# A change to a kernel

A Trainium2 kernel in raw Bass. Each change is traced through the code before it is run; then its result is given, and at the end why.

## The inputs

From the reference program:

~~~python
D_MODEL = 1024
BATCH = 1
SEQ = 512
DEPTH = 2
N_MIXERS = 2
N_NSA_LAYERS = (DEPTH + N_MIXERS - 1) // N_MIXERS
N_SSD_LAYERS = DEPTH // N_MIXERS
NSA_HEADS = 16
NSA_HEAD_DIM = 64
NSA_KV_GROUPS = 4
NSA_HEADS_PER_GROUP = NSA_HEADS // NSA_KV_GROUPS
COMP_BLOCK = 32
COMP_STRIDE = 16
COMP_HIDDEN = 256
SEL_BLOCK = 64
N_SELECT = 16
N_LOCAL_BLOCKS = 2
WINDOW = 512
N_BRANCHES = 3
WIN_Q_BLOCK = 128
SEL_Q_BLOCK = 16
NSA_Q_DIM = NSA_HEADS * NSA_HEAD_DIM
NSA_KV_DIM = NSA_KV_GROUPS * NSA_HEAD_DIM
NSA_PROJ_DIM = NSA_Q_DIM + 2 * N_BRANCHES * NSA_KV_DIM + NSA_HEADS * N_BRANCHES
SSD_EXPAND = 2
SSD_D_INNER = SSD_EXPAND * D_MODEL
SSD_HEAD_DIM = 64
SSD_HEADS = SSD_D_INNER // SSD_HEAD_DIM
SSD_GROUPS = 4
SSD_STATE = 128
SSD_CONV = 4
SSD_CHUNK = 128
SSD_CONV_DIM = SSD_D_INNER + 2 * SSD_GROUPS * SSD_STATE
SSD_PROJ_DIM = SSD_D_INNER + SSD_CONV_DIM + SSD_HEADS
FFN_HIDDEN = 2816
FFN_CONV = 3
RMS_EPS = 1e-6
NEG_INF = -1e30
SEL_FORCE = 1e9
DEPTH_2 = 1
CHUNK = 64
def setup_inputs(seed=0):
    out = dict(first_inputs(seed))
    for name, value in second_inputs(seed + 1).items():
        if name != "x":
            out[name + "_2"] = value
    return out
def setup_inputs(seed=0):
    import zlib
    import numpy as np
    out = dict(_drawn_inputs(seed))
    spreads = {}
    factors = {'ssd_conv_b': 3.601, 'ssd_d': 3.685, 'ada_b_2': 3.679, 'norm_gains_2': 8.0}
    for name, (base, spread) in spreads.items():
        noise = np.random.default_rng([zlib.crc32(name.encode()), seed]).standard_normal(out[name].shape)
        drawn = base * np.exp(spread * noise) if base else spread * noise
        out[name] = __import__('jax').numpy.asarray(drawn.astype(out[name].dtype))
    for name, factor in factors.items():
        out[name] = (out[name] * factor).astype(out[name].dtype)
    return out
~~~

## The kernel

This version passes the check below. Parts that the changes do not touch are left out, as marked.

~~~python
from contextlib import ExitStack
import numpy as np
import concourse.bass as bass
from concourse import mybir
F32 = mybir.dt.float32
F32R = mybir.dt.float32r
ALU = mybir.AluOpType
ACT = mybir.ActivationFunctionType
AX = mybir.AxisListType
P = 128
S = 512
NT = S // P
D = 1024
KD = D // P
# ... lines 15 to 17 left out
HD = 64
NQ = 8
NC = (S - 32) // 16 + 1
SH = 32
# ... lines 22 to 25 left out
QSCALE = HD ** -0.5
ADA_SLICE = 768
# ... lines 28 to 33 left out
START, COUNT, BLOCKS, PER_TILE, DRAM_AT = {}, {}, {}, {}, {}
# ... lines 35 to 49 left out
XT = {}
_n = 0
for _name, _k in OPERANDS:
    XT[_name] = _n
    _n += _k
EV, MV = {}, {}
_n = 0
for _name, _k in [("NSA_IN", 17), ("UP1", 44), ("SSD_IN", 41), ("UP2", 44), ("CONV_IN", 24), ("UP3", 44)]:
    EV[_name] = _n
# ... lines 59 to 61 left out
    MV[_name] = _n
# ... lines 63 to 73 left out
class Chain:
    def __init__(self, eng, sem):
        self.eng, self.sem, self.n, self.off = eng, sem, 0, 0
    def __call__(self, ins):
        ins.then_inc(self.sem, 1)
        self.n += 1
        return self.n + self.off
    def wait(self, value=None):
        self.eng.wait_ge(self.sem, self.n + self.off if value is None else value)
def static(i):
    return isinstance(i, int)
def walk(eng, n, step, chain=None, per=0):
# ... lines 86 to 88 left out
    if groups > 2:
        before = chain.n if chain else 0
        with eng.Fori(1, groups - 1) as i:
            if chain:
                chain.off = (i - 1) * per
            for c in range(4):
                step(c, i)
        if chain:
            assert chain.n - before == per, (chain.n - before, per)
            chain.n = before + per * (groups - 2)
            chain.off = 0
    for c in range(4 * (groups - 1), n):
        step(c, 0)
def ssd_walk(eng, step, zone, chain=None, per_conv=0, per_z=0):
    for c in range(4):
        step(c, 0)
    for is_z, (a, b), per in ((False, (1, 6), per_conv), (True, (6, 10), per_z)):
        zone["z"] = is_z
        before = chain.n if chain else 0
        with eng.Fori(a, b) as i:
            if chain:
                chain.off = (i - a) * per
            for c in range(4):
                step(c, i)
        if chain:
            assert chain.n - before == per, (chain.n - before, per)
# ... lines 115 to 120 stand in the diff
            return ctx.enter_context(nc.semaphore(name))
        base = [16512]
        def sb(name, shape, dt=F32, at=None):
            size = 4 * int(np.prod(shape[1:]))
            size = (size + 31) // 32 * 32
            if at is None:
                at = base[0]
                base[0] += size
            assert at + size <= 229344, (name, at + size)
            t = nc.alloc_sbuf_tensor_at(name, shape, dt, offset=at)
            ends[name] = at + size
            return t
# ... lines 133 to 142 left out
        ident = sb("ident", [P, P])
        ones = sb("ones", [P, P])
# ... lines 145 to 148 left out
        mod = sb("mod", [P, 48])
# ... lines 150 to 153 left out
        def at(kb):
            return arena + int(kb * 1024)
        xhi = sb("xhi", [P, KD, S], F32R, at(0))
        xlo = sb("xlo", [P, KD, S], F32R, at(16))
        m_x = sb("m_x", [P, KD, S], F32, at(0))
        hid_hi = sb("hid_hi", [P, KF, S], F32R, at(32))
        hid_lo = sb("hid_lo", [P, KF, S], F32R, at(76))
        UP = 516
        upad = sb("upad", [P, 2, UP], F32, at(120))
        sg = sb("sg", [P, S], F32, at(124.125))
        hid = sb("hid", [P, S], F32, at(126.125))
        qkv = sb("qkv", [P, 16, S], F32, at(32))
        m_alt = sb("m_alt", [P, KD, S], F32, at(32))
        vtok = sb("vtok", [P, NT, S], F32, at(64))
# ... lines 168 to 186 stand in the diff
        cv = sb("cv", [P, CH, S], F32, at(32))
        zb = sb("zb", [P, NZ, S], F32, at(80))
        yhi = sb("yhi", [P, NZ, S], F32R, at(48))
        ylo = sb("ylo", [P, NZ, S], F32R, at(16))
        xdt = sb("xdt", [P, SH, HD], F32, at(0))
        xdec = sb("xdec", [P, SH, HD], F32, at(8))
        state = sb("state", [P, SH, HD], F32, at(16))
        btok = sb("btok", [P, 4, P], F32, at(24))
# ... lines 195 to 212 left out
        bank = [ctx.enter_context(nc.psum_tensor(f"bank{k}", [P, 512], F32)) for k in range(8)]
# ... lines 214 to 217 left out
        s_carry = [sem(f"waits_taken_{e}") for e in ("sp", "dve", "pool")]
# ... lines 219 to 221 left out
        s_ev = sem("in_tiles_taken")
        s_m = sem("out_tiles_taken")
        s_xh = sem("operand_hi_made")
        s_xt = sem("operand_lo_made")
# ... lines 226 to 249 left out
        s_kv = sem("compressed_kept")
        s_qst = sem("q_staged")
        s_S = sem("scores_made")
        s_sc = sem("scores_masked")
        s_nb = sem("negative_max_made")
        s_e = sem("exps_made")
        s_P = sem("probs_scaled")
        s_T = sem("probs_turned")
# ... lines 258 to 263 stand in the diff
        s_csil = sem("c_silu")
        s_cacc = sem("conv_sums_made")
        s_cv = sem("conv_silu_made")
        s_dt = sem("dt_steps")
        s_dta = sem("dt_act_steps")
        s_dtp = sem("dt_turned")
        s_dtk = sem("dt_kept")
        s_xtp = sem("x_turned")
# ... lines 272 to 290 left out
        def col(name, k=0, rows=P):
            c = COL[name] + k
            return par[0:rows, c:c + 1]
# ... lines 294 to 297 left out
        def _(sp):
# ... lines 299 to 302 left out
            def load(name, c, i):
                g = START[name] + c
                nb = BLOCKS[name]
                if g >= 4 or not static(i):
                    sp.wait_ge(s_raw[g % 4], 16 * (g // 4) + 16 * i)
                    if not static(i):
                        sp.sem_inc(s_carry[0], 1)
                    sp.wait_ge(s_lo, g - 3 + 4 * i)
                    if not static(i):
                        sp.sem_inc(s_carry[0], 1)
# ... lines 313 to 318 left out
        def _(pool):
# ... lines 320 to 352 left out
            before = chain.n
            per = 2 * KD - 1
            with pool.Fori(0, ADA_SLICES) as s:
# ... lines 356 to 359 left out
                for k in range(KD):
                    pool.wait_ge(s_ada_w[k % 2], 16 * (k // 2 + 1) + 16 * (KD // 2) * s)
                    pool.sem_inc(s_carry[2], 1)
# ... lines 363 to 365 left out
                    else:
# ... lines 367 to 372 left out
                        else:
                            ins.then_inc(s_ada, 1)
                            pool.wait_ge(s_ada, s + 1)
                            pool.sem_inc(s_carry[2], 1)
# ... lines 377 to 380 left out
                pool.wait_ge(s_adap, s + 1)
# ... lines 382 to 421 left out
        def _(pe):
            def stats_a(q):
# ... lines 424 to 426 left out
                for t in range(NT):
                    mm = pe.matmul(stat_ps[:, t:t + 1], ssum[:, t * P:(t + 1) * P], ones[:, 0:1],
                                   start=True, stop=True)
                mm.then_inc(s_stat, 1)
            def stats_b(q):
# ... lines 432 to 434 left out
                pe.matmul(bc_ps[:, :], ones[:, :], tmp[:, 0, :], start=True, stop=True).then_inc(s_bc, 1)
            def gemm(name, hi, lo, taken, taken_at, q=None, panels=None, others=()):
                st, nb, per = START[name], BLOCKS[name], PER_TILE[name]
                n = panels or COUNT[name]
                nbank = 4 if per == 1 else 2
                for s_, v in others:
                    pe.wait_ge(s_, v)
                def weights(c, i):
                    pe.wait_ge(s_lo, st + c + 1 + 4 * i)
                def bank_free(c, i):
                    t = c // per
                    if not static(i) or t >= nbank:
                        pe.wait_ge(taken, taken_at + t - nbank + 1 + (4 // per) * i)
                def block_of(c, kb, bk):
                    w = (st + c) % 2
                    k = kb + nb * (c % per)
                    first, last = k == 0, k == nb * per - 1
                    cols = slice(kb * P, (kb + 1) * P)
                    pe.matmul(bk, whi[w][:, cols], hi[:, k, :], start=first, stop=False)
                    pe.matmul(bk, whi[w][:, cols], lo[:, k, :], start=False, stop=False)
                    return pe.matmul(bk, wlo[w][:, cols], hi[:, k, :], start=False, stop=last)
                def step(c, i):
                    bk = psum_ap((c // per) % nbank)
                    if c in (0, 1) and static(i) and per == 1:
                        if c == 0:
                            weights(1, 0)
                            for kb in range(nb):
                                pe.wait_ge(s_xt, XT[name] + kb + 1)
                                for cc_ in (0, 1):
                                    mm = block_of(cc_, kb, psum_ap(cc_))
                                    if kb == nb - 1:
                                        mm.then_inc(s_pe, 1)
                            if q is not None:
                                stats_a(q)
                        return
                    weights(c, i)
                    if c % per == 0:
                        bank_free(c, i)
                    for kb in range(nb):
                        if static(i) and c < per:
                            pe.wait_ge(s_xt, XT[name] + kb + nb * c + 1)
                        mm = block_of(c, kb, bk)
                    mm.then_inc(s_pe, 1)
                    if static(i) and c == 2 and q is not None:
                        stats_b(q)
                walk(pe, n, step)
# ... lines 481 to 484 left out
            for c in range(17, 21):
                pe.wait_ge(s_lo, START["NSA_IN"] + c + 1)
                w = (START["NSA_IN"] + c) % 2
                for kk in range(2):
                    k = 2 * (c - 17) + kk
                    cols = slice(kk * S, (kk + 1) * S)
                    for t in range(NT):
                        tk = slice(t * P, (t + 1) * P)
                        bk = bank[4 + t][:, :]
                        pe.matmul(bk, xhi[:, k, tk], whi[w][:, cols], start=k == 0, stop=False)
                        pe.matmul(bk, xhi[:, k, tk], wlo[w][:, cols], start=False, stop=False)
                        mm = pe.matmul(bk, xlo[:, k, tk], whi[w][:, cols], start=False, stop=k == KD - 1)
                mm.then_inc(s_pe, 1)
            pe.wait_ge(s_gate, 1)
            pe.wait_ge(s_ev, 17)
            for t in range(NT):
                mm = pe.transpose(bank[1][:, t * 48:(t + 1) * 48], gt[:, t * P:(t + 1) * P], ident[0:48, 0:48])
            mm.then_inc(s_gtp, 1)
            for kv in range(2):
# ... lines 504 to 507 left out
                for hh in range(2):
                    for m in range(16):
                        mm = pe.matmul(bank[0][:, hh * P:hh * P + 4 * NC], w1st[:, m, hh * P:(hh + 1) * P],
                                       flat[:, m, :, :].rearrange("p g c -> p (g c)"), start=m == 0, stop=m == 15)
                mm.then_inc(s_cm, 1)
                pe.wait_ge(s_gelu, kv + 1)
                w2 = par[:, COL["w2"] + kv * P:COL["w2"] + (kv + 1) * P].rearrange("p (a d) -> p a d", a=2)
                for g in range(4):
                    cs = slice(g * NC, (g + 1) * NC)
                    for hh in range(2):
                        if kv == 0:
                            o = bank[2][(g % 2) * HD:(g % 2 + 1) * HD, (g // 2) * NC:(g // 2 + 1) * NC]
                            mm = pe.matmul(o, w2[:, hh, :], hg[:, hh, cs], start=hh == 0, stop=hh == 1)
                        else:
                            o = bank[3][0:NC, g * HD:(g + 1) * HD]
                            mm = pe.matmul(o, hg[:, hh, cs], w2[:, hh, :], start=hh == 0, stop=hh == 1)
                mm.then_inc(s_cm, 1)
# ... lines 525 to 584 stand in the diff
            gemm("DOWN1", hid_hi, hid_lo, s_m, MV["DOWN1"], others=[(s_ev, EV["SSD_IN"])])
            stats_a(Q_F1_POST)
            stats_b(Q_F1_POST)
            gemm("SSD_IN", xhi, xlo, s_ev, EV["SSD_IN"], Q_SSD_PRE, others=[(s_m, 16)])
            pe.wait_ge(s_dt, 8)
            pe.wait_ge(s_rb, Q_SSD_PRE + 1)
            for t in range(NT):
                for r in range(2):
                    mm = pe.transpose(bank[5][:, (2 * t + r) * SH:(2 * t + r + 1) * SH],
                                      dtt[:, r, t * P:(t + 1) * P], ident[0:SH, 0:SH])
            mm.then_inc(s_dtp, 1)
            pe.wait_ge(s_const, 2)
            pe.wait_ge(s_cv, 40)
            pe.wait_ge(s_ev, EV["UP2"])
            for c in range(NT):
                tok = slice(c * P, (c + 1) * P)
# ... lines 601 to 605 left out
                for k in range(4):
                    for r in range(4):
                        mm = pe.transpose(bank[k][:, r * P:(r + 1) * P], cv[:, 8 + 4 * k + r, tok], ident[:, :])
                    mm.then_inc(s_xtp, 1)
                if c:
                    pe.wait_ge(s_bt, c)
                if c < NT - 1:
                    for g in range(4):
                        mm = pe.transpose(bank[4][:, g * P:(g + 1) * P], cv[:, g, tok], ident[:, :])
                    mm.then_inc(s_xtp, 1)
# ... lines 616 to 618 left out
                pe.matmul(bank[5][:, SH:2 * SH], ones[:, :], dta, start=True, stop=True).then_inc(s_ac, 1)
                pe.wait_ge(s_xd, 4 * (c + 1))
                for g in range(4):
                    G = 4 * c + g
# ... lines 623 to 626 left out
                    for v in range(2):
                        U = 2 * G + v
                        if U >= 2:
                            pe.wait_ge(s_ein, U - 1)
                        if c and U - 8 >= 2:
                            pe.wait_ge(s_xe, U - 8 - 1)
                        for k in range(4):
                            hd = 8 * g + 4 * v + k
                            mm = pe.matmul(bank[v][:, k * P:(k + 1) * P],
                                           dtk[:, c, 1, hd:hd + 1].to_broadcast([P, P]), usum[:, :],
                                           start=True, stop=True)
                        mm.then_inc(s_lb, 1)
# ... lines 639 to 641 left out
                    for v in range(2):
                        U = 2 * G + v
                        pe.wait_ge(s_w, U + 1)
                        if c:
                            pe.wait_ge(s_cx, U - 8 + 1)
                            pe.wait_ge(s_stk, 4 * (c - 1) + g + 1)
                        for k in range(4):
                            hd = 8 * g + 4 * v + k
                            o = bank[yb][(hd % 2) * HD:(hd % 2 + 1) * HD, (hd // 2 % 4) * P:(hd // 2 % 4 + 1) * P]
                            mm = pe.matmul(o, xdt[:, hd, :], ebuf[:, v, k * P:(k + 1) * P],
                                           start=True, stop=c == 0, skip_group_check=True)
                            if c:
                                mm = pe.matmul(o, state[:, hd, :], xbuf[:, v, k * P:(k + 1) * P],
                                               start=False, stop=True, skip_group_check=True)
                        mm.then_inc(s_y, 1)
# ... lines 657 to 688 left out
        def _(act):
            chain = Chain(act, s_act)
            def weight_hi(g, i):
# ... lines 692 to 697 left out
                act.activation(whi[g % 2][:, 0:n], raw[g % 4][:, 0:n], ACT.Copy).then_inc(s_hi, 1)
# ... lines 699 to 701 left out
            def stats_keep(q):
                act.wait_ge(s_bc, q + 1)
                act.activation(rstd_b[:, :], bc_ps[:, :], ACT.Copy).then_inc(s_rb, 1)
# ... lines 705 to 724 left out
            def project_out(name, m):
                st, per = START[name], PER_TILE[name]
                def step(c, i):
                    weight_hi(st + c + 2, i)
                    if c % per == per - 1:
                        t = c // per
                        act.wait_ge(s_pe, st + c + 1 + 4 * i)
                        act.activation(m[:, t + (4 // per) * i, :], psum_ap(t % (4 if per == 1 else 2)), ACT.Copy)\
                            .then_inc(s_m, 1)
                walk(act, COUNT[name], step)
            def operands(name, gain, updated):
                for j in range(KD):
                    if updated is not None:
                        act.wait_ge(s_h, updated + j + 1)
                    act.activation(xhi[:, j, :], h[:, j, :], ACT.Copy, scale=gain(j)).then_inc(s_xh, 1)
                    square(h[:, j, :], j, KD)
            def ffn_post(gates_before, hidden_before):
                def post(c, i):
# ... lines 743 to 746 left out
                    else:
                        act.wait_ge(s_hid, hidden_before + t + 1)
                        act.activation(hid_hi[:, c // 2 + 2 * i, :], hid[:, :], ACT.Copy).then_inc(s_xh, 1)
# ... lines 750 to 757 left out
            act.activation(csil[:, 0:1], csil[:, 0:1], ACT.Copy).then_inc(s_csil, 1)
            def nsa_post(c, i):
                if static(i) and c == 16:
                    act.wait_ge(s_ev, 12)
                    act.dma_start(swp[0:HD, :, :], qkv[HD:P, 8:12, :]).then_inc(s_swp, 16)
                    act.dma_start(swp[HD:P, :, :], qkv[0:HD, 8:12, :]).then_inc(s_swp, 16)
                    act.dma_start(w1st[:, :, :], w_cmp[0]).then_inc(s_w1, 16)
                if static(i) and c == 16:
                    act.wait_ge(s_ev, 17)
                    chain(act.activation(gt[:, :], gt[:, :], ACT.Sigmoid))
                    chain.wait()
                    act.activation(gt[0:1, 0:1], gt[0:1, 0:1], ACT.Copy).then_inc(s_gate, 1)
            project_in("NSA_IN", nsa_post, Q_NSA_PRE)
            for kv in range(2):
                act.wait_ge(s_cm, 2 * kv + 1)
                if kv == 0:
                    act.dma_start(w1st[:, :, :], w_cmp[1]).then_inc(s_w1, 16)
                else:
                    act.wait_ge(s_cm, 2)
# ... lines 777 to 809 stand in the diff
            operands("UP1", lambda j: col("gains", 16 + j), 0)
            project_in("UP1", ffn_post(0, 0), Q_F1_PRE)
            project_out("DOWN1", m_x)
            stats_root(Q_F1_POST)
            stats_keep(Q_F1_POST)
            operands("SSD_IN", lambda j: col("gains", 32 + j), 8)
            def ssd_post(c, i):
                if c < 40:
# ... lines 818 to 823 left out
            def ssd_step(c, i):
                weight_hi(st + c + 2, i)
                if static(i) and c == 0:
                    stats_root(Q_SSD_PRE)
                    return
                if static(i) and c == 1:
# ... lines 830 to 836 left out
            act.activation(dw[:, 1, :], dw[:, 1, :], ACT.Exp, scale=-1.0).then_inc(s_dta, 1)
            act.activation(hpar[:, 2:3], hpar[:, 1:2], ACT.Exp).then_inc(s_dta, 1)
            act.wait_ge(s_dt, 2)
            act.activation(dw[:, 3, :], dw[:, 2, :], ACT.Ln).then_inc(s_dta, 1)
            for c in range(NT):
# ... lines 842 to 850 left out
                act.activation(acs[:, 1:3, :], acs[:, 1:3, :], ACT.Exp).then_inc(s_dec, 1)
                for g in range(4):
                    G = 4 * c + g
# ... lines 854 to 856 left out
                    act.activation(cbuf[:, :], bank[6][:, 0:P], ACT.Copy).then_inc(s_cbk, 1)
                    for v in range(2):
                        U = 2 * G + v
                        if c:
                            act.wait_ge(s_ein, U + 1)
                            if U - 8 >= 2:
                                act.wait_ge(s_y, U - 1)
                            act.activation(xbuf[:, v, :], bank[v][:, :], ACT.Exp).then_inc(s_xe, 1)
                        act.wait_ge(s_ein, U + 1)
                        act.activation(ebuf[:, v, :], ebuf[:, v, :], ACT.Exp).then_inc(s_ee, 1)
# ... lines 867 to 871 left out
            for g in range(4):
# ... lines 873 to 876 left out
                for j in range(4 * g, 4 * g + 4):
                    act.wait_ge(s_hid, KF + j + 1)
                    act.activation(yhi[:, j, :], zb[:, j, :], ACT.Copy).then_inc(s_xh, 1)
# ... lines 880 to 887 left out
            def modulated(updated, shift, made):
# ... lines 889 to 894 left out
                for j in range(KD):
                    act.wait_ge(s_hid, made + j + 1)
                    act.activation(xhi[:, j, :], tmp[:, j % 2, :], ACT.Identity,
                                   bias=mod[:, shift * KD + j:shift * KD + j + 1]).then_inc(s_xh, 1)
            modulated(24, 0, 2 * KF + NZ)
            def conv_post(c, i):
                if c >= 16:
                    act.wait_ge(s_hid, 2 * KF + NZ + KD + c - 16 + 1)
                    act.activation(yc_hi[:, c - 16, :], cyt[:, c % 2, :], ACT.Copy).then_inc(s_xh, 1)
# ... lines 904 to 912 left out
            def up3_post(c, i):
# ... lines 914 to 918 left out
                else:
                    act.wait_ge(s_hid, base_t + c // 2 + 1 + 2 * i)
                    act.activation(hid_hi[:, c // 2 + 2 * i, :], hid[:, :], ACT.Copy).then_inc(s_xh, 1)
# ... lines 922 to 930 left out
        def _(dve):
            chain = Chain(dve, s_dve)
            def weight_lo(g, i):
# ... lines 934 to 937 left out
                dve.tensor_tensor(wlo[g % 2][:, 0:n], raw[g % 4][:, 0:n], whi[g % 2][:, 0:n].bitcast(F32),
                                  ALU.subtract).then_inc(s_lo, 1)
# ... lines 940 to 953 left out
            def update(q, m, post_gain, name=None, pre_gain=None):
                dve.wait_ge(s_rb, q + 1)
                for j in range(KD):
# ... lines 957 to 962 left out
                    dve.tensor_tensor(h[:, j, :], tmp[:, j % 2, :], h[:, j, :], ALU.add).then_inc(s_h, 1)
                if name:
                    operand_lo(name, KD - 1, pre_gain)
            def project_out(name, m):
                st, per = START[name], PER_TILE[name]
                mv = MV[name]
                def step(c, i):
                    weight_lo(st + c + 2, i)
                    if c % per == per - 1:
                        t, ti = c // per, (4 // per) * i
                        dve.wait_ge(s_m, mv + t + 1 + ti)
# ... lines 974 to 986 left out
            def ffn_up(name, layer, xt_at, tile_at, q):
                st, ev = START[name], EV[name]
                def lo_of(c, i):
                    dve.wait_ge(s_xh, xt_at + c // 2 + 1 + 2 * i)
                    dve.tensor_tensor(hid_lo[:, c // 2 + 2 * i, :], hid[:, :],
                                      hid_hi[:, c // 2 + 2 * i, :].bitcast(F32), ALU.subtract).then_inc(s_xt, 1)
# ... lines 993 to 1002 left out
                def take(c, i):
                    v = c % 2
                    dve.wait_ge(s_pe, st + c + 1 + 4 * i)
                    dve.tensor_tensor(upad[:, v, 2:2 + S], psum_ap(c % 4), rstd_b[:, :], ALU.mult).then_inc(s_ev, 1)
# ... lines 1007 to 1010 left out
                    dve.wait_ge(s_ev, ev + c + 1 + 4 * i)
# ... lines 1012 to 1038 left out
            def nsa_take(c, i):
                dve.wait_ge(s_pe, c + 1 + 4 * i)
                if static(i) and c == 16:
                    dve.tensor_tensor(gt[:, :], bank[0][0:48, :], rstd_b[0:48, :], ALU.mult).then_inc(s_ev, 1)
                else:
                    dve.tensor_tensor(qkv[:, c + 4 * i, :], psum_ap(c % 4), rstd_b[:, :], ALU.mult)\
                        .then_inc(s_ev, 1)
            def nsa_step(c, i):
# ... lines 1047 to 1050 left out
                if static(i) and c == 1:
                    dve.wait_ge(s_rb, 1)
                    nsa_take(0, 0)
                if static(i) and c > 16:
# ... lines 1055 to 1058 left out
            for t in range(NT):
                ins = dve.tensor_scalar(vtok[:, t, :], bank[4 + t][:, :], rt[:, t:t + 1], None, ALU.mult)
            ins.then_inc(s_v, 1)
            dve.wait_ge(s_swp, 32)
            dve.wait_ge(s_ev, 12)
            for kv in range(2):
                if kv:
                    dve.wait_ge(s_cm, 1)
                for a in range(2):
                    rows = slice(a * HD, (a + 1) * HD)
                    for b in range(2):
                        src = qkv[rows, 8 + 2 * kv:10 + 2 * kv, :] if a == b else swp[rows, 2 * kv:2 * kv + 2, :]
                        src = src.rearrange("p j (c r) -> p r j c", r=16)[:, a:16:2]
                        for mh in range(2):
                            pos = par[rows, COL["pos"] + 16 * kv + 8 * mh:COL["pos"] + 16 * kv + 8 * mh + 8]
                            for jt in range(2):
                                ins = dve.tensor_tensor(
                                    flat[rows, 8 * mh:8 * mh + 8, b + 2 * jt, :], src[:, :, jt, mh:mh + NC],
                                    pos.unsqueeze(2).to_broadcast([HD, 8, NC]), ALU.add)
                ins.then_inc(s_flat, 1)
            dve.wait_ge(s_gtp, 1)
            chain(dve.tensor_copy(gtok[:, :, :].rearrange("p t n -> p (t n)"), bank[1][:, 0:NT * 48]))
            dve.wait_ge(s_cm, 2)
            dve.tensor_copy(kct[:, :, :].rearrange("p j c -> p (j c)"), bank[2][:, 0:2 * NC]).then_inc(s_kv, 1)
# ... lines 1083 to 1152 stand in the diff
            md = mod[:, :].rearrange("p (a k) -> p a k", a=6)
            for f in range(2):
                chain(dve.tensor_scalar(gmod[:, 2 * f, :], md[:, 3 * f + 1, :], 1.0, None, ALU.add))
                chain.wait()
                chain(dve.tensor_tensor(gmod[:, 2 * f, :], gmod[:, 2 * f, :], g2[:, 2 * f, :], ALU.mult))
                chain(dve.tensor_tensor(gmod[:, 2 * f + 1, :], md[:, 3 * f + 2, :], g2[:, 2 * f + 1, :], ALU.mult))
                chain.wait()
            project_out("NSA_OUT", m_alt)
            stats(Q_NSA_POST, D)
            update(Q_NSA_POST, m_alt, lambda j: col("gains", 8 + j), "UP1", lambda j: col("gains", 16 + j))
            chain(dve.memset(upad[:, :, 0:2], 0.0))
            chain.wait()
            ffn_up("UP1", 0, XT["DOWN1"], 0, Q_F1_PRE)
# ... lines 1166 to 1168 left out
            st, ev = START["SSD_IN"], EV["SSD_IN"]
# ... lines 1170 to 1172 left out
            def ssd_take(c, i):
                dve.wait_ge(s_pe, st + c + 1 + 4 * i)
                if c == 40:
                    dve.tensor_tensor(dw[:, 0, :], bank[0][0:SH, :], rstd_b[0:SH, :], ALU.mult).then_inc(s_ev, 1)
                    return
                if not static(i) or c >= 2:
                    dve.wait_ge(s_cv, c - 1 + 4 * i)
                if zone["z"]:
# ... lines 1181 to 1183 left out
                    dve.tensor_copy(small[:, 30:31], rt[:, 0:1]).then_inc(s_ev, 1)
# ... lines 1185 to 1187 left out
                dve.tensor_tensor(spad[:, 3:3 + S], psum_ap(c % 4), rstd_b[:, :], ALU.mult).then_inc(s_ev, 1)
                dve.wait_ge(s_ev, ev + c + 1 + 4 * i)
# ... lines 1190 to 1213 left out
            dve.wait_ge(s_ev, EV["UP2"])
# ... lines 1215 to 1218 left out
            dve.tensor_scalar(dw[:, 2, :], dw[:, 1, :], 1.0, None, ALU.add).then_inc(s_dt, 1)
# ... lines 1220 to 1232 left out
            dve.tensor_tensor(dw[:, 3, :], dw[:, 3, :], dw[:, 2, :], ALU.add).then_inc(s_dt, 1)
            dve.wait_ge(s_dt, 5)
            dve.scalar_tensor_tensor(out=dtt[:, 0, :], in0=dw[:, 0, :], scalar=0.0, in1=dw[:, 3, :],
                                     op0=ALU.max, op1=ALU.add).then_inc(s_dt, 1)
# ... lines 1237 to 1245 left out
            for c in range(NT):
# ... lines 1247 to 1262 left out
                dve.tensor_tensor(acs[:, 1, :], acs[:, 2, :], acs[:, 0, :], ALU.subtract).then_inc(s_acv, 1)
                dve.wait_ge(s_dec, c + 1)
                def segments(g, v):
                    U = 8 * c + 2 * g + v
                    dve.wait_ge(s_lb, U + 1)
                    if U >= 2:
                        dve.wait_ge(s_y, U - 1)
                    for k in range(4):
                        hd = 8 * g + 4 * v + k
# ... lines 1272 to 1275 left out
                def weights(g, v):
                    U = 8 * c + 2 * g + v
                    dve.wait_ge(s_ee, U + 1)
# ... lines 1279 to 1282 left out
                for g in range(4):
                    G = 4 * c + g
# ... lines 1285 to 1475 left out
~~~

## The check

Each version is built for the chip and then run in the instruction-level simulator with its race detector on. The run must end, and the outputs must be finite and agree with the reference within bounds. A version can fail by a data race, a semaphore race, a deadlock, NaN or inf, wrong values, a read of memory that it has not written, or a refusal by the build. The simulator fills memory that was never written with NaN and refuses most reads of bytes that still belong to an earlier tile.

## Change 1, to the kernel above

~~~diff
--- before.py
+++ after.py
@@ -115,6 +115,26 @@
             chain.n, chain.off = before + per * (b - a), 0
     zone["z"] = False
     step(40, 0)
+def some(value):
+    return not static(value) or value > 0
+def unit(k, lag, t, j, jp):
+    k -= lag
+    if k < 0:
+        return None if jp is None else (k + 8, jp, t - 1)
+    return None if j is None else (k, j, t)
+def tiles_of_q(eng, body, chain=None, per=0):
+    body(0, 0, None)
+    for j in range(2):
+        a = 4 * j + 1
+        before = chain.n if chain else 0
+        with eng.Fori(a, a + 3) as t:
+            if chain:
+                chain.off = (t - a) * per
+            body(t, j, j)
+        if chain:
+            assert chain.n - before == per, (chain.n - before, per)
+            chain.n, chain.off = before + 3 * per, 0
+        body(a + 3, 1 if j == 0 else None, j)
 def build(nc, w8, w11, xT, params, heads, w_cmp, w_ada, out, stop=None):
     with ExitStack() as ctx:
         def sem(name):
@@ -168,19 +188,19 @@
         swp = sb("swp", [P, 4, S], F32, at(72))
         flat = sb("flat", [P, 16, 4, NC], F32, at(80))
         w1st = sb("w1st", [P, 16, 256], F32, at(88))
-        pbuf = sb("pbuf", [P, 2, 2, S], F32, at(80))
-        pt = sb("pt", [P, 2, 2, S], F32, at(88))
-        qst = sb("qst", [P, S], F32, at(96))
+        pbuf = sb("pbuf", [P, 4, 2, S], F32, at(80))
+        pt = sb("pt", [P, 2, 2, S], F32, at(96))
         hg = sb("hg", [P, 2, 4 * NC], F32, at(104))
         kct = sb("kct", [P, 2, NC], F32, at(105))
         vct = sb("vct", [NC, 4, HD], F32, at(105.5))
-        pcmp = sb("pcmp", [P, 2, 32], F32, at(106.5))
+        pcmp = sb("pcmp", [P, 4, 32], F32, at(106.5))
         ptc = sb("ptc", [NC, 2, P], F32, at(107))
         gt = sb("gt", [48, S], F32, at(108))
+        qst = sb("qst", [P, S], F32, at(108))
         gtok = sb("gtok", [P, NT, 48], F32, at(110))
         mbig = sb("mbig", [P, S], F32, at(111))
         mcmp = sb("mcmp", [P, NT, NC], F32, at(113))
-        stat = sb("stat", [P, 2, 32], F32, at(113.75))
+        stat = sb("stat", [P, 4, 32], F32, at(123.25))
         ada_acc = sb("ada_acc", [P, ADA_SLICE], F32, at(114))
         ada_w = sb("ada_w", [P, 2, ADA_SLICE], F32, at(117))
         rowok = sb("rowok", [P, 1], F32, at(123))
@@ -258,6 +278,9 @@
         s_tv = sem("turned_kept_dve")
         s_ta = sem("turned_kept_act")
         s_pv = sem("pv_made")
+        s_oh = sem("output_halves_hi")
+        s_ol = sem("output_halves_taken")
+        s_mod = sem("modulation_kept")
         s_ada_w = [sem(f"ada_w_landed{k}") for k in range(2)]
         s_ada = sem("ada_slices_summed")
         s_adap = sem("ada_slices_spread")
@@ -525,60 +548,65 @@
             pe.wait_ge(s_kv, 2)
             pe.wait_ge(s_v, 1)
             pe.wait_ge(s_gtp, 1)
-            for j in range(2):
-                with pe.Fori(4 * j, 4 * j + 4) as t:
-                    def scores(u):
-                        qt, a = u // 2, u % 2
-                        rows = slice(a * HD, (a + 1) * HD)
-                        n = (qt + 1) * P
-                        q_ = qst[rows, qt * P:(qt + 1) * P]
-                        if u:
-                            pe.wait_ge(s_sc, u + 8 * t)
-                        pe.matmul(bank[0][:, 0:n], q_, qkv[rows, 12 + j, 0:n], start=True, stop=True)
-                        pe.matmul(bank[1][:, 0:n], q_, qkv[rows, 14 + j, 0:n], start=True, stop=True)
-                        pe.matmul(bank[2][:, 0:NC], q_, kct[rows, j, :], start=True, stop=True).then_inc(s_S, 1)
-                    def turn(u):
-                        qt = u // 2
-                        pe.wait_ge(s_P, 1 + u + 8 * t)
-                        if u:
-                            pe.wait_ge(s_tv, u + 8 * t)
-                            pe.wait_ge(s_ta, u + 8 * t)
-                        for r in range(2):
-                            for kb in range(qt + 1):
-                                ks = slice(kb * P, (kb + 1) * P)
-                                pe.transpose(bank[3 + r][:, ks], pbuf[:, u % 2, r, ks], ident[:, :])
-                        pe.transpose(bank[5][0:NC, 0:P], pcmp[:, u % 2, 0:NC], ident[:, :]).then_inc(s_T, 1)
-                    def pv(u):
-                        qt, a = u // 2, u % 2
-                        o = bank[6][a * HD:(a + 1) * HD, qt * P:(qt + 1) * P]
-                        pe.wait_ge(s_tv, 1 + u + 8 * t)
-                        pe.wait_ge(s_ta, 1 + u + 8 * t)
-                        if u == 0:
-                            pe.wait_ge(s_xt, XT["NSA_OUT"] + t)
-                        g = 2 * j + a
-                        for r in range(2):
-                            for kb in range(qt + 1):
-                                pe.matmul(o, vtok[:, kb, r * 256 + g * HD:r * 256 + (g + 1) * HD],
-                                          pt[:, u % 2, r, kb * P:(kb + 1) * P], start=r == 0 and kb == 0, stop=False,
-                                          skip_group_check=True)
-                        pe.matmul(o, vct[:, g, :], ptc[:, u % 2, :], start=False, stop=True,
-                                  skip_group_check=True).then_inc(s_pv, 1)
+            def scores(u, j, t):
+                qt, a, U = u // 2, u % 2, u + 8 * t
+                rows = slice(a * HD, (a + 1) * HD)
+                n = (qt + 1) * P
+                q_ = qst[rows, qt * P:(qt + 1) * P]
+                if u == 0:
                     pe.wait_ge(s_qst, 1 + t)
-                    scores(0)
-                    for u in range(8):
-                        if u < 7:
-                            scores(u + 1)
-                        turn(u)
-                        if u:
-                            pv(u - 1)
-                    pv(7)
-                    pe.wait_ge(s_ada, 1 + t)
-                    for f in range(ADA_SLICE // P):
-                        mm = pe.matmul(bank[7][:, f:f + 1], ada_acc[:, f * P:(f + 1) * P], ones[:, 0:1],
-                                       start=True, stop=True)
-                    mm.then_inc(s_adap, 1)
-            outs = [(s_ev, EV["UP1"]), (s_sc, 64), (s_tv, 64), (s_ta, 64)]
-            gemm("NSA_OUT", xhi, xlo, s_m, MV["NSA_OUT"], others=outs)
+                if some(U):
+                    pe.wait_ge(s_sc, U)
+                pe.matmul(bank[0][:, 0:n], q_, qkv[rows, 12 + j, 0:n], start=True, stop=True)
+                pe.matmul(bank[1][:, 0:n], q_, qkv[rows, 14 + j, 0:n], start=True, stop=True)
+                pe.matmul(bank[2][:, 0:NC], q_, kct[rows, j, :], start=True, stop=True).then_inc(s_S, 1)
+            def turn(u, j, t):
+                qt, U = u // 2, u + 8 * t
+                pe.wait_ge(s_P, 1 + U)
+                if some(U):
+                    pe.wait_ge(s_tv, U)
+                    pe.wait_ge(s_ta, U)
+                for r in range(2):
+                    for kb in range(qt + 1):
+                        ks = slice(kb * P, (kb + 1) * P)
+                        pe.transpose(bank[3 + r][:, ks], pbuf[:, u % 4, r, ks], ident[:, :])
+                pe.transpose(bank[5][0:NC, 0:P], pcmp[:, u % 4, 0:NC], ident[:, :]).then_inc(s_T, 1)
+            def pv(u, j, t):
+                qt, a, U = u // 2, u % 2, u + 8 * t
+                o = bank[6 + qt // 2][a * HD:(a + 1) * HD, (qt % 2) * P:(qt % 2 + 1) * P]
+                pe.wait_ge(s_tv, 1 + U)
+                pe.wait_ge(s_ta, 1 + U)
+                if u == 0 and some(t):
+                    pe.wait_ge(s_ol, t)
+                if u == 4 and some(t):
+                    pe.wait_ge(s_xt, XT["NSA_OUT"] + t)
+                g = 2 * j + a
+                for r in range(2):
+                    for kb in range(qt + 1):
+                        pe.matmul(o, vtok[:, kb, r * 256 + g * HD:r * 256 + (g + 1) * HD],
+                                  pt[:, u % 2, r, kb * P:(kb + 1) * P], start=r == 0 and kb == 0, stop=False,
+                                  skip_group_check=True)
+                pe.matmul(o, vct[:, g, :], ptc[:, u % 2, :], start=False, stop=True,
+                          skip_group_check=True).then_inc(s_pv, 1)
+            def spread_ada(t):
+                pe.wait_ge(s_ada, 1 + t)
+                if some(t):
+                    pe.wait_ge(s_mod, t)
+                for f in range(ADA_SLICE // P):
+                    mm = pe.matmul(bank[2][:, 256 + f:257 + f], ada_acc[:, f * P:(f + 1) * P], ones[:, 0:1],
+                                   start=True, stop=True)
+                mm.then_inc(s_adap, 1)
+            def tile(t, j, jp):
+                for k in range(8 if j is not None else 3):
+                    for stage, lag in ((scores, 0), (turn, 2), (pv, 3)):
+                        at_ = unit(k, lag, t, j, jp)
+                        if at_:
+                            stage(*at_)
+                    if k == 6:
+                        spread_ada(t)
+            tiles_of_q(pe, tile)
+            outs = [(s_ev, EV["UP1"]), (s_sc, 64), (s_tv, 64), (s_ta, 64), (s_mod, 8)]
+            gemm("NSA_OUT", xhi, xlo, s_m, MV["NSA_OUT"], others=outs + [(s_ol, 8)])
             stats_a(Q_NSA_POST)
             stats_b(Q_NSA_POST)
             gemm("UP1", xhi, xlo, s_ev, EV["UP1"], Q_F1_PRE, others=[(s_m, 8)])
@@ -777,33 +805,36 @@
                 act.activation(hg[:, :, :], bank[0][:, 0:2 * P].rearrange("p (a c) -> p a c", a=2)[:, :, 0:4 * NC],
                                ACT.Gelu_apprx_tanh).then_inc(s_gelu, 1)
             act.wait_ge(s_cm, 4)
-            for j in range(2):
-                with act.Fori(4 * j, 4 * j + 4) as t:
-                    def exps(u):
-                        qt = u // 2
-                        n = (qt + 1) * P
-                        b = u % 2
-                        act.wait_ge(s_nb, 1 + u + 8 * t)
-                        for r in range(2):
-                            act.activation(pbuf[:, b, r, 0:n], pbuf[:, b, r, 0:n], ACT.Exp, scale=QSCALE,
-                                           bias=stat[:, b, 4 + r:5 + r], accum_out=stat[:, b, 8 + r:9 + r])\
-                                .then_inc(s_e, 1)
-                        act.activation(pcmp[:, b, 0:NC], pcmp[:, b, 0:NC], ACT.Exp, scale=QSCALE,
-                                       bias=stat[:, b, 6:7], accum_out=stat[:, b, 10:11]).then_inc(s_e, 1)
-                    def keep(u):
-                        n = (u // 2 + 1) * P
-                        act.wait_ge(s_T, 1 + u + 8 * t)
-                        if u >= 2:
-                            act.wait_ge(s_pv, u - 1 + 8 * t)
-                        act.activation(ptc[:, u % 2, :], bank[5][0:NC, 0:P], ACT.Copy)
-                        act.activation(pt[:, u % 2, 1, 0:n], bank[4][:, 0:n], ACT.Copy).then_inc(s_ta, 1)
-                    exps(0)
-                    for u in range(8):
-                        if u < 7:
-                            exps(u + 1)
-                        keep(u)
-                    act.wait_ge(s_pv, 8 + 8 * t)
-                    act.activation(xhi[:, t, :], bank[6][:, :], ACT.Copy).then_inc(s_xh, 1)
+            def exps(u, j, t):
+                qt, b, U = u // 2, u % 4, u + 8 * t
+                n = (qt + 1) * P
+                act.wait_ge(s_nb, 1 + U)
+                for r in range(2):
+                    act.activation(pbuf[:, b, r, 0:n], pbuf[:, b, r, 0:n], ACT.Exp, scale=QSCALE,
+                                   bias=stat[:, b, 4 + r:5 + r], accum_out=stat[:, b, 8 + r:9 + r])\
+                        .then_inc(s_e, 1)
+                act.activation(pcmp[:, b, 0:NC], pcmp[:, b, 0:NC], ACT.Exp, scale=QSCALE,
+                               bias=stat[:, b, 6:7], accum_out=stat[:, b, 10:11]).then_inc(s_e, 1)
+            def keep_turned(u, j, t):
+                n, U = (u // 2 + 1) * P, u + 8 * t
+                act.wait_ge(s_T, 1 + U)
+                if some(U - 1):
+                    act.wait_ge(s_pv, U - 1)
+                act.activation(ptc[:, u % 2, :], bank[5][0:NC, 0:P], ACT.Copy)
+                act.activation(pt[:, u % 2, 1, 0:n], bank[4][:, 0:n], ACT.Copy).then_inc(s_ta, 1)
+            def tile(t, j, jp):
+                for k in range(8 if j is not None else 3):
+                    for stage, lag in ((exps, 0), (keep_turned, 2)):
+                        at_ = unit(k, lag, t, j, jp)
+                        if at_:
+                            stage(*at_)
+                    if k == 7:
+                        act.wait_ge(s_pv, 4 + 8 * t)
+                        act.activation(xhi[:, t, 0:256], bank[6][:, 0:256], ACT.Copy).then_inc(s_oh, 1)
+                    if (k == 3 or j is None and k == 2) and jp is not None:
+                        act.wait_ge(s_pv, 8 * t)
+                        act.activation(xhi[:, t - 1, 256:512], bank[7][:, 0:256], ACT.Copy).then_inc(s_xh, 1)
+            tiles_of_q(act, tile)
             project_out("NSA_OUT", m_alt)
             stats_root(Q_NSA_POST)
             stats_keep(Q_NSA_POST)
@@ -1083,70 +1114,70 @@
             dve.wait_ge(s_cm, 4)
             dve.tensor_copy(vct[:, :, :].rearrange("p g d -> p (g d)"), bank[3][0:NC, 0:4 * HD]).then_inc(s_kv, 1)
             chain.wait()
-            for j in range(2):
-                before, per = chain.n, 8 * 3 + 2
-                with dve.Fori(4 * j, 4 * j + 4) as t:
-                    chain.off = (t - 4 * j) * per
-                    def masked(u):
-                        qt, b = u // 2, u % 2
-                        n = (qt + 1) * P
-                        dve.wait_ge(s_S, 1 + u + 8 * t)
-                        if u >= 2:
-                            dve.wait_ge(s_T, u - 1 + 8 * t)
-                        dve.sem_inc(s_carry[1], 1)
-                        for r in range(2):
-                            dve.tensor_tensor_reduce(pbuf[:, b, r, 0:n], bank[r][:, 0:n], mbig[:, S - n:S], 1.0,
-                                                     -3e38, ALU.add, ALU.max, stat[:, b, r:r + 1])
-                        dve.tensor_tensor_reduce(pcmp[:, b, 0:NC], bank[2][:, 0:NC], mcmp[:, qt, :], 1.0,
-                                                 -3e38, ALU.add, ALU.max, stat[:, b, 2:3]).then_inc(s_sc, 1)
-                        dve.wait_ge(s_sc, 1 + u + 8 * t)
-                        dve.tensor_scalar(stat[:, b, 4:7], stat[:, b, 0:3], -QSCALE, None, ALU.mult)\
-                            .then_inc(s_nb, 1)
-                    def scaled(u):
-                        qt, b = u // 2, u % 2
-                        n = (qt + 1) * P
-                        dve.wait_ge(s_e, 3 + 3 * u + 24 * t)
-                        chain(dve.reciprocal(stat[:, b, 12:15], stat[:, b, 8:11]))
-                        hd = (8 * j + 4 * b) - 4 * j
-                        gsel = gtok[:, qt, bass.ds(3 * hd + 3 * t + 1, 2)]
-                        gcmp = gtok[:, qt, bass.ds(3 * hd + 3 * t, 1)]
-                        chain.wait()
-                        dve.tensor_tensor(stat[:, b, 16:18], stat[:, b, 12:14], gsel, ALU.mult)
-                        if qt == 0:
-                            chain(dve.scalar_tensor_tensor(out=stat[:, b, 18:19], in0=stat[:, b, 14:15],
-                                                           scalar=rowok[:, 0:1], in1=gcmp,
-                                                           op0=ALU.mult, op1=ALU.mult))
-                        else:
-                            chain(dve.tensor_tensor(stat[:, b, 18:19], stat[:, b, 14:15], gcmp, ALU.mult))
-                        chain.wait()
-                        chain(dve.tensor_scalar(pcmp[:, b, 0:NC], pcmp[:, b, 0:NC], stat[:, b, 18:19], None,
-                                                ALU.mult))
-                        dve.tensor_scalar(pbuf[:, b, 0, 0:n], pbuf[:, b, 0, 0:n], stat[:, b, 16:17], None, ALU.mult)
-                        dve.tensor_scalar(pbuf[:, b, 1, 0:n], pbuf[:, b, 1, 0:n], stat[:, b, 17:18], None,
-                                          ALU.mult).then_inc(s_P, 1)
-                    def keep(u):
-                        n = (u // 2 + 1) * P
-                        dve.wait_ge(s_T, 1 + u + 8 * t)
-                        if u >= 2:
-                            dve.wait_ge(s_pv, u - 1 + 8 * t)
-                        dve.tensor_copy(pt[:, u % 2, 0, 0:n], bank[3][:, 0:n]).then_inc(s_tv, 1)
+            def masked(u, j, t):
+                qt, b, U = u // 2, u % 4, u + 8 * t
+                n = (qt + 1) * P
+                if u == 0:
                     dve.tensor_copy(qst[:, :], qkv[:, t, :]).then_inc(s_qst, 1)
-                    masked(0)
-                    for u in range(8):
-                        if u < 7:
-                            masked(u + 1)
-                        if u:
-                            keep(u - 1)
-                        scaled(u)
-                    keep(7)
-                    dve.wait_ge(s_xh, XT["NSA_OUT"] + 1 + t)
-                    chain(dve.tensor_tensor(xlo[:, t, :], bank[6][:, :], xhi[:, t, :].bitcast(F32), ALU.subtract))
-                    dve.wait_ge(s_adap, 1 + t)
-                    chain(dve.tensor_copy(mod[:, bass.ds(6 * t, 6)], bank[7][:, 0:6]))
-                    chain.wait()
-                    dve.tensor_copy(stat[:, 0, 31:32], stat[:, 0, 16:17]).then_inc(s_xt, 1)
-                assert chain.n - before == per, (chain.n - before, per)
-                chain.n, chain.off = before + 4 * per, 0
+                dve.wait_ge(s_S, 1 + U)
+                if some(U - 3):
+                    dve.wait_ge(s_T, U - 3)
+                dve.sem_inc(s_carry[1], 1)
+                for r in range(2):
+                    dve.tensor_tensor_reduce(pbuf[:, b, r, 0:n], bank[r][:, 0:n], mbig[:, S - n:S], 1.0,
+                                             -3e38, ALU.add, ALU.max, stat[:, b, r:r + 1])
+                dve.tensor_tensor_reduce(pcmp[:, b, 0:NC], bank[2][:, 0:NC], mcmp[:, qt, :], 1.0,
+                                         -3e38, ALU.add, ALU.max, stat[:, b, 2:3]).then_inc(s_sc, 1)
+                dve.wait_ge(s_sc, 1 + U)
+                dve.tensor_scalar(stat[:, b, 4:7], stat[:, b, 0:3], -QSCALE, None, ALU.mult)\
+                    .then_inc(s_nb, 1)
+            def scaled(u, j, t):
+                qt, b, U = u // 2, u % 4, u + 8 * t
+                n = (qt + 1) * P
+                dve.wait_ge(s_e, 3 + 3 * u + 24 * t)
+                chain(dve.reciprocal(stat[:, b, 12:15], stat[:, b, 8:11]))
+                gate = 3 * (4 * j + 4 * (u % 2))
+                gsel = gtok[:, qt, bass.ds(gate + 3 * t + 1, 2)]
+                gcmp = gtok[:, qt, bass.ds(gate + 3 * t, 1)]
+                chain.wait()
+                dve.tensor_tensor(stat[:, b, 16:18], stat[:, b, 12:14], gsel, ALU.mult)
+                if qt == 0:
+                    chain(dve.scalar_tensor_tensor(out=stat[:, b, 18:19], in0=stat[:, b, 14:15],
+                                                   scalar=rowok[:, 0:1], in1=gcmp,
+                                                   op0=ALU.mult, op1=ALU.mult))
+                else:
+                    chain(dve.tensor_tensor(stat[:, b, 18:19], stat[:, b, 14:15], gcmp, ALU.mult))
+                chain.wait()
+                chain(dve.tensor_scalar(pcmp[:, b, 0:NC], pcmp[:, b, 0:NC], stat[:, b, 18:19], None,
+                                        ALU.mult))
+                dve.tensor_scalar(pbuf[:, b, 0, 0:n], pbuf[:, b, 0, 0:n], stat[:, b, 16:17], None, ALU.mult)
+                dve.tensor_scalar(pbuf[:, b, 1, 0:n], pbuf[:, b, 1, 0:n], stat[:, b, 17:18], None,
+                                  ALU.mult).then_inc(s_P, 1)
+            def keep_turned(u, j, t):
+                n, U = (u // 2 + 1) * P, u + 8 * t
+                dve.wait_ge(s_T, 1 + U)
+                if some(U - 1):
+                    dve.wait_ge(s_pv, U - 1)
+                dve.tensor_copy(pt[:, u % 2, 0, 0:n], bank[3][:, 0:n]).then_inc(s_tv, 1)
+            def tile(t, j, jp):
+                for k in range(8 if j is not None else 3):
+                    for stage, lag in ((masked, 0), (scaled, 1), (keep_turned, 2)):
+                        at_ = unit(k, lag, t, j, jp)
+                        if at_:
+                            stage(*at_)
+                    if k == 0 and jp is not None:
+                        dve.wait_ge(s_oh, t)
+                        dve.tensor_tensor(xlo[:, t - 1, 0:256], bank[6][:, 0:256],
+                                          xhi[:, t - 1, 0:256].bitcast(F32), ALU.subtract).then_inc(s_ol, 1)
+                    if (k == 3 or j is None and k == 2) and jp is not None:
+                        dve.wait_ge(s_xh, XT["NSA_OUT"] + t)
+                        dve.tensor_tensor(xlo[:, t - 1, 256:512], bank[7][:, 0:256],
+                                          xhi[:, t - 1, 256:512].bitcast(F32), ALU.subtract).then_inc(s_xt, 1)
+                    if k == 7:
+                        dve.wait_ge(s_adap, 1 + t)
+                        dve.tensor_copy(mod[:, bass.ds(6 * t, 6)], bank[2][:, 256:262]).then_inc(s_mod, 1)
+            tiles_of_q(dve, tile, chain, 8 * 3)
+            dve.wait_ge(s_mod, 8)
             chain(dve.tensor_tensor(mod[:, :], mod[:, :], par[:, COL["ada_b"]:COL["ada_b"] + 48], ALU.add))
             chain.wait()
             g2 = par[:, COL["gains2"]:COL["gains2"] + 32].rearrange("p (a k) -> p a k", a=4)
~~~

### Trace

1. Hunks in order.
   - Helpers: `some`, `unit`, `tiles_of_q` (tile 0 peeled, Fori 1..3, tile 4, Fori 5..7, drain call t=8).
   - SBUF: `pbuf` has 4 slots at 80, `pt` at 96, `pcmp` and `stat` have 4 slots (`stat` moves to 123.25), `qst` moves to 108.
   - Semaphores: `s_oh`, `s_ol`, `s_mod`.
   - PE: software-pipelined stages with lags 0/2/3; PV output split over banks 6 and 7; the ada spread moves from bank 7 to `bank[2][:, 256:262]`.
   - ACT: lags 0/2, `xhi` written in halves.
   - DVE: lags 0/1/2, `xlo` in halves, `mod` copied from bank 2.

2. Do the SBUF moves overlap live data? `pbuf` is 4·2·2 KiB = 16 KiB, 80..96, over `flat` and part of `w1st`. `pt` is 8 KiB, 96..104, over the rest of `w1st`. PE's last reads of both precede its last `s_cm` increment; DVE takes `dve.wait_ge(s_cm, 4)` before the first masked write. `hg` starts at 104. `pcmp` is 512 B, 106.5..107, and `ptc` fills 107..108. `stat` is 512 B, 123.25..123.75, beyond `rowok` (32 B at 123) and `ada_w` (117..123). `upad` (120..124.03) is memset only after `project_out("NSA_OUT", …)`. No live overlap is printed.

3. `qst` at 108..110 lies on `gt`. PE's transposes of `gt` raise `s_gtp`, and DVE takes `dve.wait_ge(s_gtp, 1)` before its first `qst` copy. For later tiles, that copy follows masked(7), which waited `s_S` for scores(7), the old `qst`'s last reader. Both reuses are ordered.

4. Does the unit arithmetic cover every unit? t=0 with jp None: scores 0..7, turn 0..5, pv 0..4. At t=1, turn at k=0 gives (6, j, 0) and pv at k=0 gives (5, j, 0). `body(4, 1, 0)` runs trailing units with j=0, t-1=3. The drain `body(8, None, 1)` has k=0..2: turn 6,7; pv 5,6,7; DVE scaled 7 and keep 6,7. Each of 64 units runs once per stage.

5. Chain count: `scaled` makes 3 increments. Tile 0 has seven scaled units (21), each loop tile eight (24 = `per`), the drain one. The assertion holds, and `chain.off = (t - a) * per` gives continuous values. The gate index 3·(4j+4(u%2))+3t equals the old `hd` formula.

6. Reuse with four slots: masked(U) waits `s_T` ≥ U-3, so unit U-4 is turned before its slot is rewritten; its exps and scaling precede that turn. `pt` and `ptc` have two slots; both keeps wait `s_pv` ≥ U-1, so unit U-2 has been consumed. Skips at U≤3 and U≤1 are for fresh slots.

7. Could the pipeline deadlock? At PE k, turn(k-2) needs scaled(k-2) and keep(k-3), both in DVE's k-1, plus ACT's keep(k-3) in its k-1. DVE keep(k-2) needs turn(k-2) and pv(k-4), the latter at PE k-1. ACT at k=7 needs pv(3), issued at PE k=6. DVE's `s_adap` wait at k=7 needs the PE spread at k=6. Next tile: pv(0) at k=3 waits `s_ol` t, raised at DVE k=0; pv(4) at k=7 waits `s_xt` XT+t, raised at DVE k=3 after ACT's `s_pv` 8t, whose pv(7) is at PE k=2. No cycle appears.

8. Banks 6 and 7. ACT reads bank 6 after `s_pv` 4+8t, while later PV units 4..7 write bank 7. DVE reads bank 6 after `s_oh`, and pv(0) waits `s_ol`. Bank 7 is read by ACT, then by DVE after `s_xh`; pv(4) waits `s_xt`. These are ordered by whole bank. NSA_OUT waits `s_ol` 8 for the first halves, `s_xt` for the second.

9. Bank 2 now has two users. In tile 0 at k=6, PE issues scores(6), ending with a matmul into `bank[2][:, 0:NC]`; then turn(4), pv(3), then `spread_ada`, writing `bank[2][:, 256 + f:257 + f]`. DVE's masked(6) reads `bank[2][:, 0:NC]` after `s_S` ≥ 7. Is the spread held until that read is finished?
   - scores(6) waited `s_sc` ≥ 6, which covers masked(0..5) only.
   - turn(4) waits `s_P` ≥ 5, `s_tv` ≥ 4, `s_ta` ≥ 4: scaled(4) and keep(3) at DVE k=5, before masked(6).
   - pv(3) waits `s_tv`, `s_ta` ≥ 4, also k=5 on DVE.
   - the spread waits `s_ada` ≥ 1 and, from t=1, `s_mod` ≥ t, which concerns the previous tile.
   None follows masked(6). The first wait that does is `s_sc` ≥ 7 in scores(7), after the spread.

10. Is disjointness of columns enough? Columns 0:31 and 256:262 are different bytes, and `start=True` clears bits, not data, so values survive. But the Trainium skill on PSUM states that a TensorE write and a VectorE read of one bank and quadrant together raise a collision even at disjoint columns, and that guarding is by bank × quadrant. All four quadrants are written, and masked reads all 128 partitions.

11. Can they meet in time? keep(3) ends DVE k=5 and helps release pv(3). DVE then enters masked(6): two 512-column reductions, then the bank 2 read. Meanwhile PE runs five PV matmuls and the six one-column spread matmuls. The intervals are close, and the pattern repeats in tiles 0..7. The old code kept the spread in bank 7, apart from the scores.

12. The other side: the `mod` copy at DVE k=7 reads bank 2 after `s_adap`. PE's scores(7) precedes masked(7), hence precedes the copy. The next scores(0) waits `s_qst`, raised by a later DVE instruction in its strict FIFO, so after the copy; NSA_OUT waits `s_mod` 8. This half is closed, and `dve.wait_ge(s_mod, 8)` guards the `mod` add.

13. Weighing: addressing, slots, counts and progress hold. The one open access is the k=6 spread into bank 2 beside masked(6)'s read, with no ordering wait. Values would agree if only bytes were compared, which leaves room for a pass. The forecast is a PSUM bank conflict, first in tile 0.

Verdict before the run: it fails with a data race (chance of passing: 42 in 100).

### Result

The version failed with a data race.

~~~text
PsumBankConflict: PSUM bank conflict (core 0): DVE READ(bank2) and the earlier PE WRITE(bank2) both use PSUM bank 2, partitions 0-31, and nothing orders them: the earlier instruction is PE instruction #656 and engine DVE is only synchronized with PE instructions through #641.
Prior Instruction I-2152 :  PE Matmult out=[dt.float32@bank2_set+258:[[512, 128], [1, 1]]] in=[dt.float32@ones_63_set:[[128, 128], [1, 1]], dt.float32@ada_acc_98_set+256:[[768, 128], [1, 128]]] start_tensor_calc=True stop_tensor_calc=True tile_size=(128, 128) tile_position=(0, 0) 
Current Instruction I-9840 : DVE TENSOR_TENSOR_REDUCE_ADD_MAX out=[dt.float32@pcmp_90_set+64:[[128, 128], [1, 31]], dt.float32@stat_97_set+66:[[128, 128], [1, 1]]] in=[dt.float32@bank2_set:[[512, 128], [1, 31]], dt.float32@mcmp_96_set+93:[[124, 128], [1, 31]], -300000000000000000000000000000000000000, 1] isa_opcode=174 verify=True op_name=TENSOR_TENSOR_REDUCE_ADD_MAX rd1_en=True subdim=0 shape=CustomDveShape.TTSS imm2=0.0 row=1 perf_max=0 stateful=False 
~~~

## Trying a fix

Step 9 found it: `bank2_set+258` is the spread's f=2, PE #656. The DVE read with `mcmp_90`-side offsets `mcmp_98`-free, `mcmp_97`-free is masked(6): `mcmp_93_set`-like names aside, offset 93 gives qt 3 and `pcmp` offset 64 slot 2. The spread must wait `s_sc` ≥ 7 + 8t.

~~~diff
--- before.py
+++ after.py
@@ -591,4 +591,5 @@
             def spread_ada(t):
                 pe.wait_ge(s_ada, 1 + t)
+                pe.wait_ge(s_sc, 7 + 8 * t)
                 if some(t):
                     pe.wait_ge(s_mod, t)
~~~

The count 7 + 8t is raised by the last bank 2 read of masked(6), so the spread follows it. DVE reaches masked(6) using only PE work up to scores(6), already issued, so no wait cycle appears. The next `s_sc` increment needs scores(7), behind this wait, so the count cannot race. Step 12 covers the later copy. The remaining risk is a second fault hidden in the new pipeline, likely a small one. Chance of passing: 84 in 100.

The patched version passed the check.

The run confirms that the added `s_sc` wait orders the spread after masked(6); the patched version was not run on a chip. It cures the fault, giving up only the spread's overlap with masked(6), since `scores(7)` waits for the same count. The printed cause garbles its names: for "`mcmp_90`-side offsets", "`mcmp_98`-free, `mcmp_97`-free" and "`mcmp_93_set`-like names", the message has `pcmp_90_set+64`, `stat_97_set+66` and `mcmp_96_set+93`. No other place to mend shows.

## Why change 1 failed

The rule, in the message and in the Trainium skill on PSUM, is one engine at a time per bank and quadrant, even at disjoint columns. The earlier kernel kept the spread in bank 7, which the scores never used. An overlap on a chip raises `PSUM_COLLISION`, mostly with wrong read data; the missing order leaves that possible (not run).

The trace in hindsight. Step 9 decided it, listing every wait before the spread and finding none after `masked(6)`; step 10 supplied the bank rule.

Step 11 is false in "Meanwhile PE runs five PV matmuls and the six one-column spread matmuls". `keep_turned(3)` also helps release `turn(4)`, which waits `s_tv` ≥ 4, so seven transposes come first: 7 + 5 + 6 = 18 instructions.

Step 13's "which leaves room for a pass" is false: the checker tests order by bank, so agreeing bytes do not save the version, and on a chip the skill says colliding reads mostly return wrong data.

The first result settles whether disjoint columns excuse the pair: they do not. The patched version keeps the lines behind the slot, count and progress checks of steps 2 to 8, and the order of step 12. Its pass agrees with them but tests none of them alone.

To carry over. When a change moves a small PSUM result into a bank that another stage uses, list each wait between the new write and the other engine's last read of that bank, and treat disjoint columns in the same quadrants as a conflict unless a wait orders the two accesses.
